# A change to a kernel

A Trainium2 kernel in Tile for eight cores. Each change is traced through the code before it is run; then its result is given, and at the end why.

## The inputs

From the reference program:

~~~python
D_MODEL = 1024
BATCH = 1
SEQ = 1024
DEPTH = 1
ATTN_HEADS = 8
ATTN_HEAD_DIM = 64
ATTN_V_DIM = 2 * ATTN_HEAD_DIM
ATTN_WIDTH = ATTN_HEADS * 2 * ATTN_HEAD_DIM
Q_BLOCK = 128
CONV_WIDTH = 512
CONV_K = 3
POOL_WINDOWS = (2, 4, 8, 16)
POOL_GROUP = 128
POOL_WIDTH = POOL_GROUP * len(POOL_WINDOWS)
N_BRANCH = 3
D_FF = -(-8 * D_MODEL // (3 * 256)) * 256
EPS = 1e-6
OFF_Q = 0
OFF_K = OFF_Q + ATTN_WIDTH
OFF_V = OFF_K + ATTN_WIDTH
OFF_CB = OFF_V + ATTN_WIDTH
OFF_CC = OFF_CB + CONV_WIDTH
OFF_CH = OFF_CC + CONV_WIDTH
OFF_POOL = OFF_CH + CONV_WIDTH
OFF_GATE = OFF_POOL + POOL_WIDTH
IN_COLS = OFF_GATE + N_BRANCH * D_MODEL
kernel_name = "hybrid_diffattn_conv_pool_gated"
_drawn_inputs = setup_float32
def setup_float32(seed: int = 0) -> dict:
    key = jax.random.key(0)
    ks = jax.random.split(key, 24)
    f32 = jnp.float32
    nrm = lambda k, shape, fan_in: jax.random.normal(k, shape, f32) * fan_in ** -0.5
    gain = lambda k, shape: 1.0 + 0.02 * jax.random.normal(k, shape, f32)
    L, D = DEPTH, D_MODEL
    return {
        "x": jax.random.normal(ks[0], (BATCH, SEQ, D), f32),
        "g_pre_mix": gain(ks[1], (L, D)),
        "w_in": nrm(ks[2], (L, D, IN_COLS), D),
        "b_gate": 0.02 * jax.random.normal(ks[3], (L, N_BRANCH * D), f32),
        "lambda_q1": 0.1 * jax.random.normal(ks[4], (L, ATTN_HEAD_DIM), f32),
        "lambda_k1": 0.1 * jax.random.normal(ks[5], (L, ATTN_HEAD_DIM), f32),
        "lambda_q2": 0.1 * jax.random.normal(ks[6], (L, ATTN_HEAD_DIM), f32),
        "lambda_k2": 0.1 * jax.random.normal(ks[7], (L, ATTN_HEAD_DIM), f32),
        "subln_g": gain(ks[8], (L, ATTN_V_DIM)),
        "w_attn_proj": nrm(ks[9], (L, ATTN_WIDTH, D), ATTN_WIDTH),
        "conv_w": nrm(ks[10], (L, CONV_K, CONV_WIDTH), CONV_K),
        "w_conv_proj": nrm(ks[11], (L, CONV_WIDTH, D), CONV_WIDTH),
        "pool_w": nrm(ks[12], (L, len(POOL_WINDOWS), POOL_GROUP, POOL_GROUP), POOL_GROUP),
        "pool_scale": 1.0 + 0.1 * jax.random.normal(ks[13], (L, POOL_WIDTH), f32),
        "w_pool_proj": nrm(ks[14], (L, POOL_WIDTH, D), POOL_WIDTH),
        "w_out": nrm(ks[15], (L, D, D), D),
        "g_post_mix": gain(ks[16], (L, D)),
        "g_pre_ffn": gain(ks[17], (L, D)),
        "w_gate_up": nrm(ks[18], (L, D, 2 * D_FF), D),
        "w_down": nrm(ks[19], (L, D_FF, D), D_FF),
        "g_post_ffn": gain(ks[20], (L, D)),
    }
def setup_float32(seed=0):
    import zlib
    import numpy as np
    out = dict(_drawn_inputs(seed))
    spreads = {}
    factors = {'b_gate': 8.0,
     'lambda_k1': 4.161,
     'lambda_q2': 4.429,
     'subln_g': 6.254,
     'g_post_mix': 3.472,
     'g_pre_ffn': 3.462,
     'g_post_ffn': 18.538,
     'pool_scale': 2.692}
    for name, (base, spread) in spreads.items():
        noise = np.random.default_rng([zlib.crc32(name.encode()), seed]).standard_normal(out[name].shape)
        drawn = base * np.exp(spread * noise) if base else spread * noise
        out[name] = __import__('jax').numpy.asarray(drawn.astype(out[name].dtype))
    for name, factor in factors.items():
        out[name] = (out[name] * factor).astype(out[name].dtype)
    return out
def setup_inputs():
    return {k: jnp.asarray(v).astype(jnp.bfloat16) for k, v in setup_float32(0).items()}
~~~

## The kernel

This version passes the check below. Parts that the changes do not touch are left out, as marked.

~~~python
import numpy as np
from concourse import mybir
import concourse.bass as bass
from concourse.libnrt import PhysicalAddress, get_dma_mask_from_physical, logical_to_physical_core_id
BF = mybir.dt.bfloat16
F32 = mybir.dt.float32
AF = mybir.ActivationFunctionType
ALU = mybir.AluOpType
AX = mybir.AxisListType
ET = mybir.EngineType
G8 = [list(range(8))]
EPS = 1e-6
NEG = -30000.0
OFF_Q, OFF_K, OFF_V = 0, 1024, 2048
OFF_CB, OFF_CC, OFF_CH, OFF_POOL, OFF_GATE = 3072, 3584, 4096, 4608, 5120
DFF = 2816
KB = 1024
PIECES = ((0, 384), (384, 256), (640, 256), (896, 128))
def input_shard_spec():
    return {}
def _bands():
    bf = mybir.dt.np(BF)
    t = np.zeros((8, 128, 8, 128), np.float64)
    a = np.arange(128)
    dist = a[None, :] - a[:, None]
    for r in range(8):
        w = 2 ** (r // 2 + 1)
# ... lines 28 to 32 left out
        t[r, :, 5] = (dist + 128 < w) / w
        first = ((dist >= 0) & (dist < w)) / np.minimum(a + 1, w)[None, :] - (dist == 0)
        t[r, :, 6] = first.astype(bf).astype(np.float64)
        t[r, :, 7] = first - t[r, :, 6]
    return t.astype(bf)
def kernel(tc, ins, outs):
    nc = tc.nc
    out = outs[0]
    sync, act, dve, pool, pe = nc.sync, nc.scalar, nc.vector, nc.gpsimd, nc.tensor
    btab = nc.inline_tensor(_bands(), name="band_table")
    w_in = ins["w_in"][0]
    x_in = ins["x"][0]
    pid = sync.partition_id()
    with (
        tc.sbuf_pool(name="big", bufs=1) as big,
        tc.sbuf_pool(name="mix", bufs=1) as mix,
        tc.sbuf_pool(name="con", bufs=1) as con,
        tc.sbuf_pool(name="tmp", bufs=2) as tmp,
        tc.psum_pool(name="ps", bufs=1) as psp,
        tc.manual_schedule(),
    ):
        def bt(shape, dt, name, off):
            return big.tile(shape, dt, name=name, offset=off)
        def mt(shape, dt, name, off, **kw):
            return mix.tile(shape, dt, name=name, offset=off, **kw)
        def ps1(shape=(128, 512), dt=F32):
            return psp.tile(list(shape), dt, name="b1", tag="b1", bufs=4)
        def pso(dt=F32):
            return ps1((128, 128), dt)[:]
        def ps2():
            return psp.tile([128, 1024], F32, name="b2", tag="b2", bufs=2)
        xsh = [bt([128, 4, 1024], BF, f"xs{h}", 8 * h * KB) for h in range(2)]
        xs = lambda i: xsh[i // 4][:, i % 4, :]
        xT = bt([128, 8, 1024], BF, "xT", 16 * KB)
        wi = bt([128, 8, 1024], BF, "wi", 32 * KB)
        wap = bt([128, 8, 1024], BF, "wap", 48 * KB)
        wcp = bt([128, 4, 1024], BF, "wcp", 64 * KB)
        wpp = bt([128, 4, 1024], BF, "wpp", 72 * KB)
        wo = bt([128, 8, 1024], BF, "wo", 80 * KB)
        guf = [bt([128, 8, 2, 512], BF, f"gu{b}", (96 + 16 * b) * KB) for b in range(3)]
        T = 144
        def ld_x(i):
            sync.dma_start(out=xs(i), in_=x_in[i * 128:(i + 1) * 128, :])
        def ld_w(dst0, n, src0, mul):
            sync.dma_start(
                out=wi[:, :, dst0:dst0 + n],
                in_=w_in[:, bass.ds(pid * mul + src0, n)].rearrange("(k p) n -> p k n", p=128),
            )
        quad = con.tile([128, 128], F32, name="quad")
        rows = con.tile([32, 128], BF, name="rows")
        R_GPRE, R_GFFN, R_PSC, R_BG, R_SUB, R_LAM = 0, 8, 16, 20, 23, 24
        zero = con.tile([128, 128], BF, name="zero")
        dve.memset(zero[:], 0.0)
        pool.memset(rows[:], 0.0)
        ident = con.tile([128, 128], BF, name="ident")
        maskn = con.tile([128, 128], BF, name="maskn")
        pool.memset(ident[:], 0.0)
        pool.affine_select(out=ident[:], in_=ident[:], compare_op=ALU.not_equal, fill=1.0,
                           base=0, pattern=[[-1, 128]], channel_multiplier=1)
        ones = con.tile([128, 128], F32, name="ones")
        pool.memset(ones[:], 1.0)
        pool.memset(maskn[:], 0.0)
        pool.affine_select(out=maskn[:], in_=maskn[:], compare_op=ALU.is_ge, fill=NEG,
                           base=0, pattern=[[-1, 128]], channel_multiplier=1)
        mhalf = con.tile([128, 1], F32, name="mhalf")
        pool.memset(mhalf[:], -0.5)
        epst = con.tile([128, 1], F32, name="epst")
        pool.memset(epst[:], EPS)
        pool.memset(quad[:], 0.0)
        for k in range(-3, 4):
            pool.affine_select(out=quad[:], in_=quad[:], compare_op=ALU.not_equal, fill=1.0,
                               base=32 * k, pattern=[[-1, 128]], channel_multiplier=1)
        identS = con.tile([128, 128], BF, name="identS")
        maskS = con.tile([128, 128], BF, name="maskS")
        pool.memset(identS[:], 0.0)
        pool.memset(maskS[:], 0.0)
        for k in (64, -64):
            pool.affine_select(out=identS[:], in_=identS[:], compare_op=ALU.not_equal, fill=1.0,
                               base=k, pattern=[[-1, 128]], channel_multiplier=1)
        for h in range(2):
            r = slice(64 * h, 64 * h + 64)
            pool.affine_select(out=maskS[r, :], in_=maskS[r, :], compare_op=ALU.is_ge, fill=NEG,
                               base=0 if h else 64, pattern=[[-1, 128]], channel_multiplier=1)
        def row(r, src, n=1, w=128):
            sync.dma_start(out=rows[r:r + n, 0:w], in_=src)
        vec = lambda nm: ins[nm][0].rearrange("(c p) -> c p", p=128)
        ld_x(0)
        row(R_GPRE, vec("g_pre_mix"), 8)
        for i in range(1, 4):
            ld_x(i)
        ld_w(0, 128, OFF_Q, 128)
        ld_w(128, 128, OFF_K, 128)
        row(R_SUB, ins["subln_g"][0:1, :])
        row(R_BG, ins["b_gate"][0].rearrange("(c p) -> c p", p=1024)[:, bass.ds(pid * 128, 128)], 3)
        ld_w(256, 128, OFF_V, 128)
        row(R_LAM, ins["lambda_q1"][0:1, :], 1, 64)
        row(R_LAM + 1, ins["lambda_k1"][0:1, :], 1, 64)
        ld_x(4)
        row(R_LAM + 2, ins["lambda_q2"][0:1, :], 1, 64)
        row(R_LAM + 3, ins["lambda_k2"][0:1, :], 1, 64)
        ld_x(5)
        row(R_PSC, vec("pool_scale"), 4)
        row(R_GFFN, vec("g_pre_ffn"), 8)
        ld_x(6)
        ld_w(384, 64, OFF_CB, 64)
        ld_w(448, 64, OFF_POOL, 64)
        ld_w(512, 64, OFF_CC, 64)
        ld_w(576, 64, OFF_CH, 64)
        ld_x(7)
        cwb = con.tile([128, 3, 64], BF, name="cwb")
        sync.dma_start(out=cwb[:], in_=ins["conv_w"][0:1, :, bass.ds(pid * 64, 64)].to_broadcast([128, 3, 64]))
        for b in (1, 2, 0):
            ld_w(640 + 128 * b, 128, OFF_GATE + 1024 * b, 128)
        bands = mt([128, 8, 128], BF, "bands", 23 * KB)
        sync.dma_start(out=bands[:], in_=btab[bass.ds(pid, 1), :, :, :].rearrange("o p a b -> (o p) a b"))
        xown = con.tile([128, 1024], BF, name="xown")
        gpm = con.tile([128, 1024], BF, name="gpm")
        gpf = con.tile([128, 256], BF, name="gpf")
        poolw = mt([128, 4, 128], BF, "poolw", 25 * KB)
        sync.dma_start(out=xown[:], in_=x_in[bass.ds(pid * 128, 128), :])
        sync.dma_start(out=poolw[:], in_=ins["pool_w"][0].rearrange("g c d -> c g d"))
        sync.dma_start(out=wcp[:], in_=ins["w_conv_proj"][0].rearrange("(k p) n -> p k n", p=128))
        sync.dma_start(out=wpp[:], in_=ins["w_pool_proj"][0].rearrange("(k p) n -> p k n", p=128))
        for nm_, t_ in (("w_attn_proj", wap), ("w_out", wo)):
            for hf_ in range(2):
                sync.dma_start(out=t_[:, hf_ * 4:(hf_ + 1) * 4, :],
                               in_=ins[nm_][0][hf_ * 512:(hf_ + 1) * 512, :].rearrange("(k p) n -> p k n", p=128))
        sync.dma_start(out=gpm[:], in_=ins["g_post_mix"][0:1, :].to_broadcast([128, 1024]))
        for q in range(4):
            sync.dma_start(out=gpf[q * 32:(q + 1) * 32, :], in_=ins["g_post_ffn"][0:1, q * 256:(q + 1) * 256].to_broadcast([32, 256]))
        wgu = ins["w_gate_up"][0]
        def ld_gu(t, b, us=(0, 1), ks=((0, 8),)):
            n = min(512, DFF - b * 512)
            for u in us:
                for k0, k1 in ks:
                    sync.dma_start(out=t[:, k0:k1, u, :n],
                                   in_=wgu[k0 * 128:k1 * 128, u * DFF + b * 512:u * DFF + b * 512 + n].rearrange("(k p) n -> p k n", p=128))
        ld_gu(guf[0], 0)
        def rstd_of(dst, ss):
            pool.tensor_scalar(out=dst, in0=ss, scalar1=EPS, scalar2=None, op0=ALU.add)
            pool.tensor_tensor(out=dst, in0=dst, in1=mhalf[:].to_broadcast(list(dst.shape)), op=ALU.pow)
        cols = con.tile([128, 32], F32, name="cols")
        gpre = cols[:, R_GPRE:R_GPRE + 8]
        gffn = cols[:, R_GFFN:R_GFFN + 8]
        psc = cols[:, R_PSC:R_PSC + 4]
        bgh = con.tile([128, 3], F32, name="bgh")
        subs = con.tile([128, 1], F32, name="subs")
        nlam = con.tile([128, 1], F32, name="nlam")
        gprec = con.tile([128, 8], F32, name="gprec")
        def warm(cnt, one=False):
            p = ps1() if one else ps2()
            for n in range(cnt):
                pe.matmul(p[:, 0:128], zero[:], zero[:], start=True, stop=True)
        def small_g():
            p = psp.tile([128, 2048], BF, name="b2", tag="b2", bufs=2)
            pe.transpose(p[:, 0:8], rows[0:8, :], ident[0:8, 0:8])
            dve.tensor_copy(out=gprec[:], in_=p[:, 0:8])
        lp = con.tile([64, 2], F32, name="lp")
        def small_rest():
            p = ps1((128, 32), BF)
            pe.transpose(p[:], rows[:], ident[0:32, 0:32])
            dve.tensor_copy(out=cols[:], in_=p[:])
            for j in range(2):
                pool.tensor_tensor(out=lp[:, j:j + 1], in0=cols[0:64, R_LAM + 2 * j:R_LAM + 2 * j + 1],
                                   in1=cols[0:64, R_LAM + 2 * j + 1:R_LAM + 2 * j + 2], op=ALU.mult)
        def small_lam():
            p = ps1((128, 2))
            pe.matmul(p[:], ones[0:64, :], lp[:], start=True, stop=True)
            lexp = con.tile([128, 2], F32, name="lexp")
            act.activation(out=lexp[:], in_=p[:], func=AF.Exp)
            dve.scalar_tensor_tensor(out=nlam[:], in0=lexp[:, 1:2], scalar=-0.2, in1=lexp[:, 0:1], op0=ALU.add, op1=ALU.subtract)
            dve.tensor_scalar(out=subs[:], in0=cols[:, R_SUB:R_SUB + 1], scalar1=0.8, scalar2=None, op0=ALU.mult)
            dve.tensor_scalar(out=bgh[:], in0=cols[:, R_BG:R_BG + 3], scalar1=0.5, scalar2=None, op0=ALU.mult)
        xss = con.tile([128, 8], F32, name="xss")
        xr = con.tile([128, 8], F32, name="xr")
        xs3b = con.tile([128, 1], F32, name="xs3b")
        Rb = bt([128, 512], F32, "Rb", 4 * KB)
        dg = bt([128, 8, 128], BF, "dg", 6 * KB)
        xhl = con.tile([128, 8], F32, name="xhl")
        xhb = con.tile([128, 4], BF, name="xhb")
        onesb = con.tile([128, 128], BF, name="onesb")
        pool.memset(onesb[:], 1.0)
        def junk_of(eng, w=1024):
            n = "ja" if eng is act else "jd"
            return tmp.tile([128, 1024], BF, name=n, tag=n, bufs=1)[:, :w]
        def sq(i, eng):
            junk = junk_of(eng)
            if eng is act:
                act.activation(out=junk, in_=xs(i), func=AF.Square, scale=1.0 / 32, accum_out=xss[:, i:i + 1])
            else:
                dve.scalar_tensor_tensor(out=junk, in0=xs(i), scalar=1.0 / 1024, in1=xs(i),
                                         op0=ALU.mult, op1=ALU.mult, accum_out=xss[:, i:i + 1])
        def rs4(h):
            s = slice(4 * h, 4 * h + 4)
            rstd_of(xr[:, s], xss[:, s])
        def xfirst():
            pts = [ps1((128, 1024), BF) for _ in range(4)]
            for i in range(4):
                for c in range(8):
                    pe.transpose(pts[c // 2][:, (c % 2) * 512 + i * 128:(c % 2) * 512 + (i + 1) * 128], xs(i)[:, c * 128:(c + 1) * 128], ident[:])
                if i < 3:
                    sq(i, dve if i % 2 else act)
            hv = slice(0, 512), slice(512, 1024)
            act.activation(out=junk_of(act, 512), in_=xs(3)[:, hv[0]], func=AF.Square, scale=1.0 / 32, accum_out=xss[:, 3:4])
            dve.scalar_tensor_tensor(out=junk_of(dve, 512), in0=xs(3)[:, hv[1]], scalar=1.0 / 1024, in1=xs(3)[:, hv[1]],
                                     op0=ALU.mult, op1=ALU.mult, accum_out=xs3b[:])
            pool.tensor_tensor(out=xss[:, 3:4], in0=xss[:, 3:4], in1=xs3b[:], op=ALU.add)
            rs4(0)
            for c in (0, 4, 1, 5, 2, 6, 3, 7):
                src = pts[c // 2][:, (c % 2) * 512:(c % 2) * 512 + 512]
                if c < 4:
                    dve.tensor_scalar(out=xT[:, c, 0:512], in0=src, scalar1=gprec[:, c:c + 1], scalar2=None, op0=ALU.mult)
                else:
                    act.activation(out=xT[:, c, 0:512], in_=src, func=AF.Copy, scale=gprec[:, c:c + 1])
        def rmm():
            dve.tensor_copy(out=xhb[:], in_=xr[:, 0:4])
            for i in range(4):
                dve.tensor_scalar(out=dg[:, i, :], in0=ident[:], scalar1=xr[:, i:i + 1], scalar2=None, op0=ALU.mult)
            dve.tensor_tensor(out=xhl[:, 0:4], in0=xr[:, 0:4], in1=xhb[:], op=ALU.subtract)
            for i in range(4):
                dve.tensor_scalar(out=dg[:, 4 + i, :], in0=ident[:], scalar1=xhl[:, i:i + 1], scalar2=None, op0=ALU.mult)
            p = ps1()
            for i in range(2):
                pe.matmul(p[:], onesb[:], dg[:, 4 * i:4 * i + 4, :].rearrange("p a b -> p (a b)"), start=(i == 0), stop=(i == 1))
            act.copy(out=Rb[:], in_=p[:])
        def xnorm1():
            rs4(1)
        def xscale1():
            act.activation(out=xs(7), in_=xs(7), func=AF.Copy, scale=xr[:, 7:8])
            for i in range(4, 7):
                dve.tensor_scalar(out=xs(i), in0=xs(i), scalar1=xr[:, i:i + 1], scalar2=None, op0=ALU.mult)
        def xtrans1(c0, c1):
            for c in range(c0, c1, 2):
                pt = ps1((128, 1024), BF) if c < 6 else psp.tile([128, 2048], BF, name="b2", tag="b2", bufs=2)
                for cc_ in range(2):
                    for j in range(4):
                        pe.transpose(pt[:, (4 * cc_ + j) * 128:(4 * cc_ + j + 1) * 128], xsh[1][:, j, (c + cc_) * 128:(c + cc_ + 1) * 128], ident[:])
                for cc_ in range(2):
                    d = xT[:, c + cc_, 512:1024]
                    sr = pt[:, cc_ * 512:(cc_ + 1) * 512]
                    if c % 4 == 0:
                        dve.tensor_scalar(out=d, in0=sr, scalar1=gprec[:, c + cc_:c + cc_ + 1], scalar2=None, op0=ALU.mult)
                    else:
                        act.activation(out=d, in_=sr, func=AF.Copy, scale=gprec[:, c + cc_:c + cc_ + 1])
        qT = bt([128, 1024], BF, "qT", (T + 0) * KB)
        kT = bt([128, 1024], BF, "kT", (T + 2) * KB)
        V = bt([128, 8, 128], BF, "V", (T + 4) * KB)
        def proj_T(col, h, two=False):
            p = ps2()[:, 0:512] if two else ps1()
            for n, k in enumerate((0, 4, 1, 5, 2, 6, 3, 7)):
                pe.matmul(p[:], wi[:, k, col:col + 128], xT[:, k, h * 512:(h + 1) * 512], start=(n == 0), stop=(n == 7))
            return p
        def qk(h, col, dst):
            p = proj_T(col, h)
            d = dst[:, h * 512:(h + 1) * 512]
            if h == 0:
                return lambda: dve.scalar_tensor_tensor(out=d, in0=p[:], scalar=1.0 if col else 0.125, in1=Rb[:], op0=ALU.mult, op1=ALU.mult)
            if col:
                dve.tensor_copy(out=d, in_=p[:])
            else:
                act.activation(out=d, in_=p[:], func=AF.Copy, scale=0.125)
        def v_(h):
            p = ps1()
            for j in range(4):
                s = 4 * h + j
                for k in range(8):
                    pe.matmul(p[:, j * 128:(j + 1) * 128], xT[:, k, s * 128:(s + 1) * 128], wi[:, k, 256:384],
                              start=(k == 0), stop=(k == 7))
            if h:
                act.copy(out=V[:, 4:8, :], in_=p[:].rearrange("p (a b) -> p a b", a=4))
                return
            def evac():
                for j in range(4):
                    act.activation(out=V[:, j, :], in_=p[:, j * 128:(j + 1) * 128], func=AF.Copy, scale=xr[:, j:j + 1])
            return evac
        GP = bt([128, 8, 128], BF, "GP", 0)
        Uc = bt([128, 8, 64], F32, "Uc", 2 * KB)
        UW = bt([128, 3, 8, 64], BF, "UW", 8 * KB)
        cps = bt([128, 8, 128], BF, "cps", 11 * KB)
        ucs = []
        def uc():
            for f in ucs:
                f()
            ucs.clear()
        def cp(h, b, two=False, late=False):
            p = ps2()[:, 0:512] if two else ps1()
            for j in range(2):
                s = 4 * h + 2 * b + j
                for k in range(8):
                    pe.matmul(p[:, j * 256:(j + 1) * 256], xT[:, k, s * 128:(s + 1) * 128], wi[:, k, 384:640],
                              start=(k == 0), stop=(k == 7))
            hc = tmp.tile([128, 2, 64], F32, name="hc")
            s0 = 4 * h + 2 * b
            pv = p[:].rearrange("p (a b) -> p a b", a=2)
            if h:
                act.copy(out=GP[:, s0:s0 + 2, :], in_=pv[:, :, 0:128])
                act.copy(out=hc[:], in_=pv[:, :, 192:256])
                dve.tensor_tensor(out=Uc[:, s0:s0 + 2, :], in0=pv[:, :, 128:192], in1=hc[:], op=ALU.mult)
            else:
                for j in range(2):
                    r = xr[:, s0 + j:s0 + j + 1]
                    act.activation(out=GP[:, s0 + j, :], in_=pv[:, j, 0:128], func=AF.Copy, scale=r)
                    act.activation(out=hc[:, j, :], in_=pv[:, j, 192:256], func=AF.Copy, scale=r)
                def umul():
                    for j in range(2):
                        r = xr[:, s0 + j:s0 + j + 1]
                        dve.scalar_tensor_tensor(out=Uc[:, s0 + j, :], in0=pv[:, j, 128:192], scalar=r, in1=hc[:, j, :],
                                                 op0=ALU.mult, op1=ALU.mult)
                ucs.append(umul)
                if not late:
                    uc()
        def taps(*js):
            for j in js:
                pool.tensor_tensor(out=UW[:, j], in0=Uc[:], in1=cwb[:, j:j + 1, :].to_broadcast([128, 8, 64]), op=ALU.mult)
        def convpool(mid):
            f = lambda t: t.rearrange("p a b -> p (a b)")
            p = ps1()
            pe.matmul(p[:, 0:64], bands[:, 6, :], GP[:, 0, 64:128], start=True, stop=False)
            pe.matmul(p[:, 0:64], bands[:, 7, :], GP[:, 0, 64:128], start=False, stop=True)
            p3 = p[:].rearrange("p (a b) -> p a b", a=8)
            pe.matmul(p3[:, 1:8, :], bands[:, 4, :], GP[:, 1:8, 64:128], start=True, stop=False)
            pe.matmul(p3[:, 1:8, :], bands[:, 5, :], GP[:, 0:7, 64:128], start=False, stop=True)
            act.copy(out=cps[:, :, 64:128], in_=p3)
            mid()
            p = ps1()
            pe.matmul(p[:], bands[:, 0, :], f(UW[:, 1]), start=True, stop=False)
            pe.matmul(p[:], bands[:, 1, :], f(UW[:, 0]), start=False, stop=False)
            pe.matmul(p[:, 64:], bands[:, 2, :], f(UW[:, 1, 0:7]), start=False, stop=False)
            pe.matmul(p[:, 64:], bands[:, 3, :], f(UW[:, 0, 0:7]), start=False, stop=False)
            pe.matmul(p[:], ident[:], f(UW[:, 2]), start=False, stop=True)
            dve.tensor_tensor(out=cps[:, :, 0:64], in0=p[:].rearrange("p (a b) -> p a b", a=8), in1=GP[:, :, 0:64], op=ALU.mult)
        ats = bt([128, 8, 128], BF, "ats", (T + 14) * KB)
        atr = mt([128, 8, 128], BF, "atr", 13 * KB)
        cpr = mt([128, 2, 512], BF, "cpr", 15 * KB)
        gts = mt([128, 3, 8, 128], BF, "gts", 0)
        gt2 = mt([128, 8, 2, 128], BF, "gt2", 17 * KB)
        gta = mt([128, 8, 128], BF, "gta", 21 * KB)
        def gate(h, g, two=False, late=False):
            p = proj_T(640 + g * 128, h, two)
            def ev():
                t = tmp.tile([128, 512], F32, name="gt", tag="f32s", bufs=2)
                if h == 0:
                    dve.tensor_tensor(out=t[:], in0=p[:], in1=Rb[:], op=ALU.mult)
                act.activation(out=t[:], in_=p[:] if h else t[:], func=AF.Tanh, scale=0.5, bias=bgh[:, g:g + 1])
                fins.append(lambda: dve.tensor_scalar(out=gts[:, g, 4 * h:4 * h + 4, :].rearrange("p a b -> p (a b)"), in0=t[:],
                                                      scalar1=0.5, scalar2=0.5, op0=ALU.mult, op1=ALU.add))
            return ev if late else ev()
        fins = []
        def fin():
            for f in fins:
                f()
            fins.clear()
        st_ = {}
        def S(i):
            W = (i + 1) * 128
            if i < 4:
                s = ps2()
                sc = [s[:, 0:W], s[:, 512:512 + W]]
            else:
                sc = [ps2()[:, 0:W] for _ in range(2)]
            for c in range(2):
                for n0 in range(0, W, 512):
                    n = min(512, W - n0)
                    pe.matmul(sc[c][:, n0:n0 + n], qT[c * 64:(c + 1) * 64, i * 128:W], kT[c * 64:(c + 1) * 64, n0:n0 + n],
                              start=True, stop=(n0 + n < W))
            for e in range(2):
                for c in range(2):
                    r = slice(c * 64, c * 64 + 64)
                    pe.matmul(sc[c][:, i * 128:W], (identS if e else ident)[r, :], (maskS if e else maskn)[r, :], start=False, stop=(e == 1))
            nm = tmp.tile([128, 2], F32, name="nm")
            ll = tmp.tile([128, 2], F32, name="ll")
            if i < 4:
                dve.tensor_reduce(out=nm[:], in_=s[:].rearrange("p (c w) -> p c w", c=2)[:, :, 0:W], axis=AX.X, op=ALU.max, negate=True)
            Ps = []
            for c in range(2):
                if i >= 4:
                    dve.tensor_reduce(out=nm[:, c:c + 1], in_=sc[c], axis=AX.X, op=ALU.max, negate=True)
                P = big.tile([128, 1024], BF, name=f"P{c}", tag=f"P{c}", offset=(T + 6 + 4 * c) * KB, bufs=2)
                act.activation(out=P[:, :W], in_=sc[c], func=AF.Exp, bias=nm[:, c:c + 1], accum_out=ll[:, c:c + 1])
                Ps.append(P)
            st_[i] = (Ps, ll)
        def DD(i):
            Ps, ll = st_[i]
            W = (i + 1) * 128
            rr = tmp.tile([128, 1], F32, name="rr")
            dve.reciprocal(out=rr[:], in_=ll[:, 1:2])
            cf = tmp.tile([128, 1], F32, name="cf")
            dve.tensor_scalar(out=cf[:], in0=ll[:, 0:1], scalar1=rr[:], scalar2=nlam[:], op0=ALU.mult, op1=ALU.mult)
            dve.scalar_tensor_tensor(out=Ps[0][:, :W], in0=Ps[1][:, :W], scalar=cf[:], in1=Ps[0][:, :W], op0=ALU.mult, op1=ALU.add)
            le = tmp.tile([128, 1], F32, name="le", tag="le", bufs=4)
            pool.tensor_scalar(out=le[:], in0=ll[:, 0:1], scalar1=ll[:, 0:1], scalar2=EPS, op0=ALU.mult, op1=ALU.mult)
            st_[i] = (Ps[0], le)
        def PT(i):
            Pd, le = st_[i]
            PTt = mix.tile([128, 8, 128], BF, name="PT", tag="PT", offset=6 * KB, bufs=2)
            st_[i] = (PTt, le)
            p = ps1((128, 1024), BF)
            for j in range(i + 1):
                pe.transpose(p[:, j * 128:(j + 1) * 128], Pd[:, j * 128:(j + 1) * 128], ident[:])
            d = PTt[:].rearrange("p a b -> p (a b)")
            W = (i + 1) * 128
            if i in (2, 5):
                act.copy(out=d[:, :W], in_=p[:, :W])
            else:
                dve.tensor_copy(out=d[:, :W], in_=p[:, :W])
        def PV(i):
            PTt, le = st_[i]
            o = pso()
            for j in range(i + 1):
                pe.matmul(o, PTt[:, j, :], V[:, j, :], start=(j == 0), stop=(j == i))
            oj = tmp.tile([128, 128], F32, name="oj")
            oc = tmp.tile([128, 128], F32, name="oc")
            dve.tensor_copy(out=oc[:], in_=o)
            os_ = tmp.tile([128, 1], F32, name="os")
            orr = tmp.tile([128, 1], F32, name="orr")
            act.activation(out=oj[:], in_=oc[:], func=AF.Square, scale=float(128 ** -0.5), accum_out=os_[:])
            pool.tensor_tensor(out=orr[:], in0=os_[:], in1=le[:], op=ALU.add)
            pool.tensor_tensor(out=orr[:], in0=orr[:], in1=mhalf[:], op=ALU.pow)
            st_[i] = (oc[:], orr)
        def yn(i):
            o, orr = st_[i]
            y = tmp.tile([128, 128], BF, name="y")
            dve.tensor_scalar(out=y[:], in0=o, scalar1=orr[:], scalar2=None, op0=ALU.mult)
            st_[i] = y
        def Y(i):
            yt = pso(BF)
            pe.transpose(yt, st_[i][:], ident[:])
            act.activation(out=ats[:, i, :], in_=yt, func=AF.Copy, scale=subs[:])
        st = con.tile([128, 16], F32, name="st")
        cc2 = mt([128, 4, 128], BF, "cc2", 10 * KB)
        pp2 = mt([128, 4, 128], BF, "pp2", 11 * KB)
        pq = mt([128, 4, 128], BF, "pq", 12 * KB)
        v3 = lambda t: t.rearrange("p (a b) -> p a b", b=128)
        m1 = mt([128, 1024], F32, "m1", 23 * KB)
        m2 = mt([128, 1024], F32, "m2", 0)
        mT = mt([128, 8, 128], BF, "mT", 4 * KB)
        def projD(wt, yt, nk, use, two=False, hs=(0, 1)):
            for h in hs:
                p = ps2()[:, 0:512] if two else ps1()
                for d in range(4):
                    for k in range(nk):
                        pe.matmul(p[:, d * 128:(d + 1) * 128], wt[:, k, (4 * h + d) * 128:(4 * h + d + 1) * 128], yt[:, k, :],
                                  start=(k == 0), stop=(k == nk - 1))
                use(h, p)
        def cptrans_a():
            for dst, lo in ((pp2, 64), (cc2, 0)):
                p = ps1((128, 512), BF)
                for j in range(4):
                    pe.transpose(p[:, j * 128:(j + 1) * 128], cpr[:, lo // 64, j * 128:(j + 1) * 128], ident[:])
                if lo:
                    act.copy(out=dst[:].rearrange("p a b -> p (a b)"), in_=p[:])
                else:
                    dve.tensor_copy(out=dst[:].rearrange("p a b -> p (a b)"), in_=p[:])
        def cptrans_b():
            p = ps1()
            for g in range(4):
                pe.matmul(p[:, g * 128:(g + 1) * 128], poolw[:, g, :], pp2[:, g, :], start=True, stop=True)
            dve.tensor_tensor(out=pq[:], in0=v3(p[:]), in1=psc.rearrange("p (a o) -> p a o", o=1).to_broadcast([128, 4, 128]), op=ALU.mult)
        def cproj(h, two=False):
            lates = []
            def use(h, p):
                late = lambda: mul(h, p)
                lates.append(late) if two else late()
            def mul(h, p):
                dve.tensor_tensor(out=v3(m1[:])[:, 4 * h:4 * h + 4], in0=v3(p[:]), in1=gt2[:, 4 * h:4 + 4 * h, 0, :], op=ALU.mult)
            projD(wcp, cc2, 4, use, two, hs=(h,))
            return lates[0] if two else None
        def pproj(h):
            def use(h, p):
                sl = slice(512 * h, 512 * h + 512)
                dve.tensor_tensor(out=v3(m2[:])[:, 4 * h:4 * h + 4], in0=v3(p[:]), in1=gt2[:, 4 * h:4 + 4 * h, 1, :], op=ALU.mult)
                pool.tensor_tensor(out=m1[:, sl], in0=m1[:, sl], in1=m2[:, sl], op=ALU.add)
            projD(wpp, pq, 4, use, hs=(h,))
        with tc.collective(replica_groups=G8, shared_outs=[cpr[:], atr[:], gt2[:], gta[:]], sems=4) as cc:
            warm(20)
            small_g()
            xfirst()
            fq = qk(0, 0, qT)
            rmm()
            sq(4, dve)
            sq(5, dve)
            fq()
            sq(6, act)
            qk(0, 128, kT)()
            small_rest()
            v_(0)()
            S(0); S(1); sq(7, dve); small_lam(); xnorm1(); DD(0); DD(1)
            cp(0, 0, late=True); xscale1(); cp(0, 1, True, late=True); PT(0); uc(); PT(1); xtrans1(0, 4); PV(0)
            xtrans1(4, 8); S(2); PV(1); yn(0); DD(2); qk(1, 0, qT); Y(0)
            act.activation(out=junk_of(act), in_=xown[:], func=AF.Square, scale=1.0 / 32, accum_out=st[:, 0:1])
            S(3); yn(1); qk(1, 128, kT); PT(2); DD(3); v_(1); Y(1); PV(2)
            S(7); yn(2); cp(1, 0); PT(3); cp(1, 1); taps(1, 0); DD(7); Y(2); PV(3); taps(2)
            S(6); g = gate(0, 1, late=True); PT(7); yn(3); g(); gate(1, 1); PV(7); DD(6); Y(3); S(5); convpool(lambda: None); fin()
            inc = cc.remote_dma_broadcast_einops(cpr[:].rearrange("p t (r c) -> p t r c", r=8), cps[:].rearrange("p s (t c) -> p s t c", t=2),
                                                 remote_sem=cc.sems[0], rearrange="R p S t c -> S p t R c")
            cc.wait_inc(cc.sems[0], inc, acquire=[cpr[:]])
            act.copy(out=guf[1][0:1, 0, 0, 0:1], in_=cps[0:1, 7, 64:65])
            ld_gu(guf[1], 1)
            ld_gu(guf[2], 2, (1,), ((0, 4),))
            yn(7); PT(6); DD(5); gate(0, 2); Y(7); PV(6)
            S(4); yn(6); fin(); gate(1, 2); PT(5); DD(4); gate(0, 0); Y(6); PV(5)
            PT(4); fin()
            inc = cc.remote_dma_broadcast_einops(gt2[:], gts[:, 1:3], remote_sem=cc.sems[3], rearrange="R p g S c -> S p R g c")
            cc.wait_inc(cc.sems[3], inc, acquire=[gt2[:]])
            act.copy(out=guf[2][0:1, 4, 1, 0:1], in_=gts[0:1, 1, 0, 0:1])
            ld_gu(guf[2], 2, (1,), ((4, 8),))
            yn(5); cptrans_a(); gate(1, 0, True); PV(4); cptrans_b(); fin(); Y(5)
            lates = [cproj(0, True), cproj(1, True)]
            yn(4); Y(4)
            gul = [bt([128, 8, 2, 512 if b < 2 else 256], BF, f"gu{3 + b}", 16 * b * KB) for b in range(3)]
            act.copy(out=guf[2][0:1, 0, 0, 0:1], in_=ats[0:1, 4, 0:1])
            ld_gu(guf[2], 2, (0,))
            act.activation(out=st[:, 8:9], in_=epst[:], func=AF.Sqrt)
            inc = cc.remote_dma_broadcast_einops(atr[:], ats[:], remote_sem=cc.sems[1], rearrange="R p S c -> S p R c")
            cc.wait_inc(cc.sems[1], inc, acquire=[atr[:]])
            inc = cc.remote_dma_broadcast_einops(gta[:], gts[:, 0], remote_sem=cc.sems[2], rearrange="R p S c -> S p R c")
            cc.wait_inc(cc.sems[2], inc, acquire=[gta[:]])
            for f in lates:
                f()
# ... lines 552 to 555 left out
        gus = guf + gul
        wd = [bt([128, 4, 1024], BF, f"wd{k}", (48 + 8 * k) * KB) for k in (2, 3, 0, 1)]
        wd.append(bt([128, 4, 1024], BF, "wd4", 80 * KB))
        wd.append(bt([128, 2, 1024], BF, "wd5", 88 * KB))
        for k in range(6):
            n = 4 if k < 5 else 2
            sync.dma_start(out=wd[k][:], in_=ins["w_down"][0][k * 512:k * 512 + n * 128, :].rearrange("(k p) n -> p k n", p=128))
        def use(h, p):
            for q in range(2):
                g = slice(4 * h + 2 * q, 4 * h + 2 * q + 2)
                dve.tensor_tensor(out=v3(m2[:])[:, g], in0=v3(p)[:, 2 * q:2 * q + 2], in1=gta[:, g, :], op=ALU.mult)
            for q in range(2):
                s = slice(512 * h + 256 * q, 512 * h + 256 * q + 256)
                g = slice(4 * h + 2 * q, 4 * h + 2 * q + 2)
                dve.tensor_tensor(out=mT[:, g, :].rearrange("p a b -> p (a b)"), in0=m1[:, s], in1=m2[:, s], op=ALU.add)
        projD(wap, atr, 8, use, True, hs=(0,))
        projD(wap, atr, 8, use, True, hs=(1,))
        mg = mt([128, 1024], BF, "mg", 10 * KB)
        hT = mt([128, 8, 128], BF, "hT", 8 * KB)
        sx = con.tile([128, 3, 5], F32, name="sx")
        pool.memset(sx[:], 0.0)
        pool.memset(sx[:, 0, 0:1], EPS)
        sm = con.tile([128, 4], F32, name="sm")
        D1 = mt([128, 128], BF, "D1", 6 * KB)
# ... lines 580 to 582 left out
        NP = len(PIECES)
        wops = [None] * NP
        two = (True, False, True, True)
        def wout(n, k0=0, k1=8):
            lo, w = PIECES[n]
            if k0 == 0:
                wops[n] = ps2()[:, 0:512] if two[n] else ps1()
            for k in range(k0, k1):
                pe.matmul(wops[n][:, :w], mT[:, k, :], wo[:, k, lo:lo + w], start=(k == 0), stop=(k == 7))
        def wsq(n):
            lo, w = PIECES[n]
            act.activation(out=junk_of(act, w), in_=wops[n][:, :w], func=AF.Square, scale=1.0 / 32, accum_out=sx[:, 0, n + 1:n + 2])
        def wmg(n):
            lo, w = PIECES[n]
            dve.tensor_tensor(out=mg[:, lo:lo + w], in0=wops[n][:, :w], in1=gpm[:, lo:lo + w], op=ALU.mult)
        def wxg(n):
            lo, w = PIECES[n]
            s = slice(lo, lo + w)
            dve.scalar_tensor_tensor(out=junk_of(dve, w), in0=mg[:, s], scalar=2.0 / 1024, in1=xown[:, s], op0=ALU.mult, op1=ALU.mult,
                                     accum_out=sx[:, 2, n + 1:n + 2])
        def wsm(n):
            lo, w = PIECES[n]
            act.activation(out=junk_of(act, w), in_=mg[:, lo:lo + w], func=AF.Square, scale=1.0 / 32, accum_out=sx[:, 1, n + 1:n + 2])
# ... lines 606 to 656 left out
        def resid(n):
            g, q = n // 4, n % 4
            gs, qs = slice(g * 32, (g + 1) * 32), slice(q * 256, (q + 1) * 256)
            dve.scalar_tensor_tensor(out=xm4[q * 32:(q + 1) * 32, g, :], in0=mg[gs, qs], scalar=r1[gs], in1=xown[gs, qs], op0=ALU.mult, op1=ALU.add)
        hf = mt([128, 22, 128], BF, "hf", 17 * KB)
        for b in range(6):
# ... lines 663 to 688 left out
            t = tmp.tile([128, 512], F32, name="ft", tag="f32s", bufs=2)
# ... lines 690 to 695 left out
            t2 = tmp.tile([128, 512], F32, name="ft2", tag="f32s", bufs=2)
# ... lines 697 to 705 left out
        ss = con.tile([128, 9], F32, name="ss")
        oall = [bt([128, 8, 256], BF, f"oall{g}", (96 + 4 * g) * KB) for g in range(4)]
        oview = out[0].rearrange("(r g s) (q c) -> g q s r c", r=8, g=4, q=4)
        def norm_a(g):
            sg = ps2()
            pe.matmul(sg[:, 0:1], quad[:], ss[:, g:g + 1], start=True, stop=True)
            act.activation(out=ss[:, 5 + g:6 + g], in_=sg[:, 0:1], func=AF.Sqrt, bias=epst[:])
            dve.reciprocal(out=ss[:, 5 + g:6 + g], in_=ss[:, 5 + g:6 + g])
            dve.scalar_tensor_tensor(out=ob[:, g, :], in0=fg[:, g, :], scalar=ss[:, 5 + g:6 + g], in1=xm4[:, g, :], op0=ALU.mult, op1=ALU.add)
        def send(cc, g):
            for arm in tc.SwitchCoreId([ET.Pool, ET.SP], n=128):
                first = arm.logical - arm.logical % 8
# ... lines 718 to 723 left out
                if rank == 0:
                    cc.wait_inc(cc.sems[g], sum(bin(m).count("1") for m in masks), acquire=[oall[g][:]])
                    for q in range(4):
                        sync.dma_start(out=oview[g, q], in_=oall[g][q * 32:(q + 1) * 32, :, :])
        with tc.collective(replica_groups=G8, shared_outs=[o[:] for o in oall], sems=4) as cc:
            def down(g, p, f0, f1):
                for f in range(f0, f1):
                    for q in range(4):
                        pe.matmul(p[q * 32:(q + 1) * 32, 0:256], hf[:, f, g * 32:(g + 1) * 32],
                                  wd[f // 4][:, f % 4, q * 256:(q + 1) * 256], start=(f == 0), stop=(f == 21))
            def close(g, p):
                act.activation(out=junk_of(act, 256), in_=p[:, 0:256], func=AF.Square, scale=1.0 / 32, accum_out=ss[:, g:g + 1])
                dve.tensor_tensor(out=fg[:, g, :], in0=p[:, 0:256], in1=gpf[:], op=ALU.mult)
# ... lines 737 to 756 left out
~~~

## The check

Each version is built for the chip and then run in the instruction-level simulator with its race detector on. The run must end, and the outputs must be finite and agree with the reference within bounds. A version can fail by a data race, a semaphore race, a deadlock, NaN or inf, wrong values, a read of memory that it has not written, or a refusal by the build. The simulator fills memory that was never written with NaN and refuses most reads of bytes that still belong to an earlier tile. Tile gives a tile its slot at its first write; tiles of one tag take their slots in the order in which the code first writes them, while other ready work may be reordered; a deadlock over slots is found when the kernel is built. The race detector takes semaphore waits and drains, with what follows from them, as order. Queue order serves between TensorE's matmuls and transposes, except in the row-tile case below; on another engine it does not order a compute instruction's write after an earlier compute instruction's read, whatever the distance. It also counts as data races, when nothing orders them, two engines on one PSUM bank and 32-partition quadrant, reads included; two matmuls from different row tiles of one tiling mode into one bank and quadrant; and two Pool instructions in which different Q7 cores both read or both write the same 16 partitions, the cores being counted from each operand's start partition. A wait on an engine's compute instruction covers its earlier compute instructions. Most reads of SBUF or PSUM bytes last written under another tensor's name are refused, padding included.

## Change 1, to the kernel above

~~~diff
--- before.py
+++ after.py
@@ -61,9 +61,14 @@
             return ps1((128, 128), dt)[:]
         def ps2():
             return psp.tile([128, 1024], F32, name="b2", tag="b2", bufs=2)
-        xsh = [bt([128, 4, 1024], BF, f"xs{h}", 8 * h * KB) for h in range(2)]
-        xs = lambda i: xsh[i // 4][:, i % 4, :]
-        xT = bt([128, 8, 1024], BF, "xT", 16 * KB)
+        x0 = bt([128, 4, 1024], BF, "xs0", 0)
+        xs = lambda i: x0[:, i, :]
+        xT = bt([128, 8, 512], BF, "xT", 16 * KB)
+        xg = bt([128, 8, 4, 128], BF, "xg", 8 * KB)
+        xo2 = bt([128, 1024], BF, "xo2", 24 * KB)
+        xm2 = bt([128, 4, 128], BF, "xm2", 26 * KB)
+        xTm = lambda k, h: xg[:, k // 4 * 4:k // 4 * 4 + 4, k % 4, :] if h else xT[:, k, :]
+        xTl = lambda k, s: xg[:, s - 4 + k // 4 * 4, k % 4, :] if s > 3 else xT[:, k, s * 128:(s + 1) * 128]
         wi = bt([128, 8, 1024], BF, "wi", 32 * KB)
         wap = bt([128, 8, 1024], BF, "wap", 48 * KB)
         wcp = bt([128, 4, 1024], BF, "wcp", 64 * KB)
@@ -80,7 +85,7 @@
             )
         quad = con.tile([128, 128], F32, name="quad")
         rows = con.tile([32, 128], BF, name="rows")
-        R_GPRE, R_GFFN, R_PSC, R_BG, R_SUB, R_LAM = 0, 8, 16, 20, 23, 24
+        R_GPRE, R_GFFN, R_PSC, R_BG, R_SUB, R_LAM, R_GPRE2 = 0, 8, 16, 20, 23, 24, 28
         zero = con.tile([128, 128], BF, name="zero")
         dve.memset(zero[:], 0.0)
         pool.memset(rows[:], 0.0)
@@ -120,25 +125,25 @@
         row(R_GPRE, vec("g_pre_mix"), 8)
         for i in range(1, 4):
             ld_x(i)
+        row(R_GPRE2, ins["g_pre_mix"][0].rearrange("(c p) -> c p", p=128)[bass.ds((pid // 4) * 4, 4), :], 4)
         ld_w(0, 128, OFF_Q, 128)
-        ld_w(128, 128, OFF_K, 128)
+        for e in range(2):
+            sync.dma_start(out=xo2[:, e * 512:(e + 1) * 512],
+                           in_=x_in[bass.ds((pid % 4) * 128 + 512, 128), bass.ds((pid // 4) * 512 if e == 0 else 512 - (pid // 4) * 512, 512)])
         row(R_SUB, ins["subln_g"][0:1, :])
         row(R_BG, ins["b_gate"][0].rearrange("(c p) -> c p", p=1024)[:, bass.ds(pid * 128, 128)], 3)
-        ld_w(256, 128, OFF_V, 128)
+        ld_w(128, 128, OFF_K, 128)
         row(R_LAM, ins["lambda_q1"][0:1, :], 1, 64)
         row(R_LAM + 1, ins["lambda_k1"][0:1, :], 1, 64)
-        ld_x(4)
         row(R_LAM + 2, ins["lambda_q2"][0:1, :], 1, 64)
         row(R_LAM + 3, ins["lambda_k2"][0:1, :], 1, 64)
-        ld_x(5)
         row(R_PSC, vec("pool_scale"), 4)
         row(R_GFFN, vec("g_pre_ffn"), 8)
-        ld_x(6)
+        ld_w(256, 128, OFF_V, 128)
         ld_w(384, 64, OFF_CB, 64)
         ld_w(448, 64, OFF_POOL, 64)
         ld_w(512, 64, OFF_CC, 64)
         ld_w(576, 64, OFF_CH, 64)
-        ld_x(7)
         cwb = con.tile([128, 3, 64], BF, name="cwb")
         sync.dma_start(out=cwb[:], in_=ins["conv_w"][0:1, :, bass.ds(pid * 64, 64)].to_broadcast([128, 3, 64]))
         for b in (1, 2, 0):
@@ -255,32 +260,29 @@
             for i in range(2):
                 pe.matmul(p[:], onesb[:], dg[:, 4 * i:4 * i + 4, :].rearrange("p a b -> p (a b)"), start=(i == 0), stop=(i == 1))
             act.copy(out=Rb[:], in_=p[:])
-        def xnorm1():
-            rs4(1)
-        def xscale1():
-            act.activation(out=xs(7), in_=xs(7), func=AF.Copy, scale=xr[:, 7:8])
-            for i in range(4, 7):
-                dve.tensor_scalar(out=xs(i), in0=xs(i), scalar1=xr[:, i:i + 1], scalar2=None, op0=ALU.mult)
-        def xtrans1(c0, c1):
-            for c in range(c0, c1, 2):
-                pt = ps1((128, 1024), BF) if c < 6 else psp.tile([128, 2048], BF, name="b2", tag="b2", bufs=2)
-                for cc_ in range(2):
-                    for j in range(4):
-                        pe.transpose(pt[:, (4 * cc_ + j) * 128:(4 * cc_ + j + 1) * 128], xsh[1][:, j, (c + cc_) * 128:(c + cc_ + 1) * 128], ident[:])
-                for cc_ in range(2):
-                    d = xT[:, c + cc_, 512:1024]
-                    sr = pt[:, cc_ * 512:(cc_ + 1) * 512]
-                    if c % 4 == 0:
-                        dve.tensor_scalar(out=d, in0=sr, scalar1=gprec[:, c + cc_:c + cc_ + 1], scalar2=None, op0=ALU.mult)
-                    else:
-                        act.activation(out=d, in_=sr, func=AF.Copy, scale=gprec[:, c + cc_:c + cc_ + 1])
+        so = con.tile([128, 2], F32, name="so")
+        def xo_norm():
+            dve.scalar_tensor_tensor(out=junk_of(dve), in0=xo2[:], scalar=1.0 / 1024, in1=xo2[:],
+                                     op0=ALU.mult, op1=ALU.mult, accum_out=so[:, 0:1])
+            pool.tensor_scalar(out=so[:, 1:2], in0=so[:, 0:1], scalar1=EPS, scalar2=None, op0=ALU.add)
+            pool.tensor_tensor(out=so[:, 1:2], in0=so[:, 1:2], in1=mhalf[:], op=ALU.pow)
+            dve.tensor_scalar(out=xo2[:, 0:512], in0=xo2[:, 0:512], scalar1=so[:, 1:2], scalar2=None, op0=ALU.mult)
+        def xo_send():
+            pt = psp.tile([128, 2048], BF, name="b2", tag="b2", bufs=2)
+            for c in range(4):
+                pe.transpose(pt[:, c * 128:(c + 1) * 128], xo2[:, c * 128:(c + 1) * 128], ident[:])
+            dve.tensor_tensor(out=xm2[:], in0=pt[:, 0:512].rearrange("p (a b) -> p a b", a=4), op=ALU.mult,
+                              in1=cols[:, R_GPRE2:R_GPRE2 + 4].rearrange("p (a o) -> p a o", o=1).to_broadcast([128, 4, 128]))
+            inc = cc.remote_dma_broadcast_einops(xg[:].rearrange("p r c n -> p r (c n)"), xm2[:].rearrange("p c n -> p (c n)"),
+                                                 remote_sem=cc.sems[4], repeat="R p f -> S p R f")
+            cc.wait_inc(cc.sems[4], inc, acquire=[xg[:]])
         qT = bt([128, 1024], BF, "qT", (T + 0) * KB)
         kT = bt([128, 1024], BF, "kT", (T + 2) * KB)
         V = bt([128, 8, 128], BF, "V", (T + 4) * KB)
         def proj_T(col, h, two=False):
             p = ps2()[:, 0:512] if two else ps1()
             for n, k in enumerate((0, 4, 1, 5, 2, 6, 3, 7)):
-                pe.matmul(p[:], wi[:, k, col:col + 128], xT[:, k, h * 512:(h + 1) * 512], start=(n == 0), stop=(n == 7))
+                pe.matmul(p[:].rearrange("p (r a) -> p r a", r=4) if h else p[:], wi[:, k, col:col + 128], xTm(k, h), start=(n == 0), stop=(n == 7))
             return p
         def qk(h, col, dst):
             p = proj_T(col, h)
@@ -296,7 +298,7 @@
             for j in range(4):
                 s = 4 * h + j
                 for k in range(8):
-                    pe.matmul(p[:, j * 128:(j + 1) * 128], xT[:, k, s * 128:(s + 1) * 128], wi[:, k, 256:384],
+                    pe.matmul(p[:, j * 128:(j + 1) * 128], xTl(k, s), wi[:, k, 256:384],
                               start=(k == 0), stop=(k == 7))
             if h:
                 act.copy(out=V[:, 4:8, :], in_=p[:].rearrange("p (a b) -> p a b", a=4))
@@ -319,7 +321,7 @@
             for j in range(2):
                 s = 4 * h + 2 * b + j
                 for k in range(8):
-                    pe.matmul(p[:, j * 256:(j + 1) * 256], xT[:, k, s * 128:(s + 1) * 128], wi[:, k, 384:640],
+                    pe.matmul(p[:, j * 256:(j + 1) * 256], xTl(k, s), wi[:, k, 384:640],
                               start=(k == 0), stop=(k == 7))
             hc = tmp.tile([128, 2, 64], F32, name="hc")
             s0 = 4 * h + 2 * b
@@ -503,24 +505,24 @@
                 dve.tensor_tensor(out=v3(m2[:])[:, 4 * h:4 * h + 4], in0=v3(p[:]), in1=gt2[:, 4 * h:4 + 4 * h, 1, :], op=ALU.mult)
                 pool.tensor_tensor(out=m1[:, sl], in0=m1[:, sl], in1=m2[:, sl], op=ALU.add)
             projD(wpp, pq, 4, use, hs=(h,))
-        with tc.collective(replica_groups=G8, shared_outs=[cpr[:], atr[:], gt2[:], gta[:]], sems=4) as cc:
+        with tc.collective(replica_groups=G8, shared_outs=[xg[:], cpr[:], atr[:], gt2[:], gta[:]], sems=5) as cc:
             warm(20)
             small_g()
             xfirst()
             fq = qk(0, 0, qT)
+            xo_norm()
+            fk = qk(0, 128, kT)
+            small_rest()
             rmm()
-            sq(4, dve)
-            sq(5, dve)
+            xo_send()
             fq()
-            sq(6, act)
-            qk(0, 128, kT)()
-            small_rest()
+            fk()
             v_(0)()
-            S(0); S(1); sq(7, dve); small_lam(); xnorm1(); DD(0); DD(1)
-            cp(0, 0, late=True); xscale1(); cp(0, 1, True, late=True); PT(0); uc(); PT(1); xtrans1(0, 4); PV(0)
-            xtrans1(4, 8); S(2); PV(1); yn(0); DD(2); qk(1, 0, qT); Y(0)
+            S(0); S(1); small_lam(); DD(0); DD(1)
+            cp(0, 0, late=True); PT(0); S(2); cp(0, 1, True, late=True); uc(); PT(1); PV(0)
+            DD(2); S(3); PV(1); yn(0); PT(2); DD(3); qk(1, 0, qT); Y(0)
             act.activation(out=junk_of(act), in_=xown[:], func=AF.Square, scale=1.0 / 32, accum_out=st[:, 0:1])
-            S(3); yn(1); qk(1, 128, kT); PT(2); DD(3); v_(1); Y(1); PV(2)
+            yn(1); qk(1, 128, kT); v_(1); Y(1); PV(2)
             S(7); yn(2); cp(1, 0); PT(3); cp(1, 1); taps(1, 0); DD(7); Y(2); PV(3); taps(2)
             S(6); g = gate(0, 1, late=True); PT(7); yn(3); g(); gate(1, 1); PV(7); DD(6); Y(3); S(5); convpool(lambda: None); fin()
             inc = cc.remote_dma_broadcast_einops(cpr[:].rearrange("p t (r c) -> p t r c", r=8), cps[:].rearrange("p s (t c) -> p s t c", t=2),
~~~

### Trace

1. The diff, hunk by hunk.
- Buffers: `xs0` at 0 to 8 KiB stays as `x0`. `xs1` (8 to 16 KiB) goes. `xT` shrinks to `[128, 8, 512]`, 16 to 24 KiB. New: `xg` at 8 KiB, `xo2` at 24 KiB, `xm2` at 26 KiB, and the index helpers `xTm` and `xTl`.
- Rows: `R_GPRE2 = 28`.
- Loads: four rows into `rows[28:32]`, two column halves into `xo2`; `ld_x(4..7)` go, and the K and V loads move.
- `xnorm1`, `xscale1`, `xtrans1` become `xo_norm` and `xo_send`, with `so`, one `b2` tile, `cc.sems[4]` and a wait acquiring `xg`.
- `proj_T`, `v_`, `cp` read `xTm` or `xTl`.
- The collective gets `xg[:]` and `sems=5`; the head of the schedule is reordered.

2. Rows and columns. `R_LAM` covers 24 to 27, so 28 to 31 are free in the 32-row tile. `small_rest` transposes all 32 rows into `cols`, and it stands before `xo_send`, which reads `cols[:, 28:32]`. The first `pool.memset(rows[:], 0.0)` precedes the loads. The writer is there.

3. Which token data lands where? Rank r loads tokens `(r % 4)*128 + 512`, with its own column half first. Rank 0: columns 0 to 511, then 512 to 1023. Rank 5: tokens 640 to 767, columns 512 to 1023, then `512 - 512 = 0`. The sum of squares sees both halves, 1024 columns; only the first half is scaled and sent. Gains come from rows `(r//4)*4`, giving chunks 4 to 7 for rank 5. On the reader, `xTm(k=0, 1)` is `xg[:, 0:4, 0, :]` and `xTm(7, 1)` is `xg[:, 4:8, 3, :]`: four ranks of 128 tokens, matching the `p (r a)` output with r=4. `xTl(5, s=6)` is `xg[:, 6, 1, :]`, rank 6, tokens 768 to 895. The values are the right ones.

4. New operands. Four transposes write 512 bf16 columns, 1 KiB, of one bank. The DVE `tensor_tensor` takes one PSUM input and `cols` from SBUF. Pool touches only `so` and `mhalf`, both SBUF. These accesses are legal for their engines.

5. Do the reordered tags stall? In `b1`, `fq` and `fk` hold two tiles, `small_rest` a third and `rmm` the fourth; `Rb` is written before `fq()` and `fk()`, and `v_(0)` can reuse an earlier slot. For tag `P0` (2 bufs), `S(2)` follows `PT(0)` and `S(3)` follows `PT(1)`. For tag `PT`, `PT(2)` follows `PV(0)`, and `PT(3)` follows `PV(1)`. For `oc`, `PV(2)` follows `yn(0)`. `ll` of `S(2)` follows `DD(0)`. Each reuse has its release earlier in code order.

6. What else lives in the bytes of the new buffers? `xg` is 8 × 4 × 128 × 2 = 8192 bytes per partition, so 8 to 16 KiB. Unchanged lines of the same pool:
`UW = bt([128, 3, 8, 64], BF, "UW", 8 * KB)`: 3 × 8 × 64 × 2 = 3072 bytes, 8 to 11 KiB.
`cps = bt([128, 8, 128], BF, "cps", 11 * KB)`: 2048 bytes, 11 to 13 KiB.
Both lie inside `xg`: ranks 0 to 2 under `UW`, ranks 3 and 4 under `cps`. Formerly they lay over `xs1`, whose last reads were in `xtrans1`, well before `taps`. `Rb` and `dg` (4 to 8 KiB) lie over `x0`, last read in `xfirst`. `GP` and `Uc` (0 to 4 KiB) also follow it.

7. Is `xg` dead before `UW` is first written? The first write is in `taps(1, 0)`, on the line with `S(7)`:
`pool.tensor_tensor(out=UW[:, j], in0=Uc[:], ...)`.
The h=1 readers of `xg` are `qk(1,0)`, `qk(1,128)`, `v_(1)`, `cp(1,0)`, `cp(1,1)`, all before it, and `gate(1, 1)` on the next line, then `gate(1, 2)` after the first broadcast and `gate(1, 0, True)` after the second. Each runs `proj_T(640 + g*128, 1)`, which reads all of `xg` through `xTm(k, 1)`. Formerly these read `xT[:, k, 512:1024]` at 16 to 32 KiB, which `UW` did not touch. So `xg` is still needed by three gates when `UW` wants its bytes.

8. Does the write go ahead, with a refused read afterwards, or does it wait? A tile gets its slot at its first write, once the tile holding the bytes is released, and a release depends on all accessors. The printed code shows that later accessors count. The `wd` loads are written before `projD(wap, ...)`; `wd[2]` and `wd[3]` sit at 48 and 56 KiB, over `wap`, which those later projections still read. The load must therefore wait for readers that come later in the code. Likewise `UW` must wait for `gate(1, 0, True)`.

9. Follow that wait.
- Pool: `UW[:, 1]` waits for the release of `xg`.
- Release of `xg`: needs the matmuls of `gate(1, 1)`, `gate(1, 2)` and `gate(1, 0)`.
- PE: `convpool` comes before `gate(1, 2)` under `tc.manual_schedule()`, and contains `pe.matmul(p[:], bands[:, 0, :], f(UW[:, 1]), ...)`, which needs `UW`.

Even if PE work could move, `gate(1, 2)` takes a `b1` tile whose first write must follow that of `convpool`'s second `b1` tile, and this first write is the matmul on `UW[:, 1]`. Also, `gate(1, 0)`'s output is in a `b2` tile, but `gate(1, 2)` alone suffices for the cycle: `UW` → `xg` release → `gate(1, 2)` → `convpool` → `UW`.

10. `cps` repeats it. `act.copy(out=cps[:, :, 64:128], in_=p3)` in `convpool` waits for the same release. The broadcast of `cps` and its Activation copy stand behind it, while later gate evacuations are on Activation too. This is a second knot of the same kind.

11. Remaining places. `gul` at 0 to 32 KiB lies over `xg`, `xo2` and `xm2`, but is loaded after the gates in code order and only has to wait. The part of the first collective after `lates` is partly left out; `send` and `_bands` are partly left out and do not enter the cycle. `repeat=` and a fifth semaphore show no conflict in printed lines.

12. Weighing. The data arithmetic of the exchange is sound; the fault is placement: `UW` and `cps` share bytes with `xg` while `xg` has three gate reads ahead. The cycle of step 9 is certain and independent of timing, and it should be found when slots are assigned at build. If the slot were handed over early instead, the gates would read `UW` bytes under `xg`'s name, a G failure; the `wd`/`wap` lines speak against that. The forecast is a deadlock.

Verdict before the run: it deadlocks (chance of passing: 3 in 100).

### Result

The version deadlocked.

~~~text
concourse.bass_interp.DeadlockException: Deadlock detected!
Tile UW_255 (needed by I-765, InstTensorTensor from kernel.py::348) is waiting for a slot of tag 'offset=8192 bytes=3072 bufs=1 align_bytes=32' of pool 'big' (bufs=1); live tiles on the bytes of that tag's free slots: xg_115.
If tiles on the same bytes must be live at the same time, give one of them other bytes, for example with offset= or a larger ring window.
Core 0, ins I-766, InstTensorTensor from kernel.py::348 deadlocked waiting for instruction I-765, InstTensorTensor from kernel.py::348 to start in instruction I-766
Core 0, ins I-773, InstTensorScalarPtr from kernel.py::425 deadlocked waiting for instruction I-766, InstTensorTensor from kernel.py::348 to start in instruction I-773
Core 0, ins I-788, InstTensorTensor from kernel.py::451 deadlocked waiting for instruction I-773, InstTensorScalarPtr from kernel.py::425 to start in instruction I-788
Core 0, ins I-789, InstTensorTensor from kernel.py::452 deadlocked waiting for instruction I-788, InstTensorTensor from kernel.py::451 to complete in instruction I-789
Core 0, ins I-790, InstTensorTensor from kernel.py::348 deadlocked waiting for instruction I-789, InstTensorTensor from kernel.py::452 to start in instruction I-790
Core 0, ins I-830, InstTensorScalarPtr from kernel.py::457 deadlocked waiting for instruction I-789, InstTensorTensor from kernel.py::452 to complete in instruction I-830
Core 0, ins I-832, InstTensorTensor from kernel.py::377 deadlocked waiting for instruction I-830, InstTensorScalarPtr from kernel.py::457 to start in instruction I-832
Core 0, ins I-833, InstActivation from kernel.py::378 deadlocked waiting for instruction I-832, InstTensorTensor from kernel.py::377 to complete in instruction I-833
Core 0, ins I-844, InstActivation from kernel.py::378 deadlocked waiting for instruction I-832, InstTensorTensor from kernel.py::377 to start in instruction I-844
Core 0, ins I-844, InstActivation from kernel.py
~~~

## Trying a fix

Steps 6 to 9 found this: UW_255 (I-765, line 348, offset 8192, 3072 bytes) waits for xg_115, which later gates read. Step 10 adds cps. Both need bytes outside xg; of the 32 KiB before wi, 27 to 32 KiB is unused and fits 3 + 2.

~~~diff
--- before.py
+++ after.py
@@ -310,6 +310,6 @@
         GP = bt([128, 8, 128], BF, "GP", 0)
         Uc = bt([128, 8, 64], F32, "Uc", 2 * KB)
-        UW = bt([128, 3, 8, 64], BF, "UW", 8 * KB)
-        cps = bt([128, 8, 128], BF, "cps", 11 * KB)
+        UW = bt([128, 3, 8, 64], BF, "UW", 27 * KB)
+        cps = bt([128, 8, 128], BF, "cps", 30 * KB)
         ucs = []
         def uc():
~~~

UW takes 27 to 30 KiB and cps 30 to 32 KiB, after xm2 and before wi, so taps and convpool no longer wait for the gates. The pool does not grow. The second tile of gul now covers both, but it already lies over xT, and the readers of UW and cps come earlier in the code. The remaining risk is a fault in the new exchange or the reordered head that the deadlock hid; the slot reuses recounted in step 5 hold. Chance of passing: 83 in 100.

The patched version passed the check.

The run confirms that the two moves suffice; neither was tested alone, and the patched version was not run on a chip. The patch cures the fault for the check: `UW` and `cps` share no bytes with `xg`, and the exchange stays whole. It gives up only the spare 5 KiB below `wi`. Every printed reader of the two comes before the line that makes `gul`, and so before its loads; that the left-out lines hold no later reader is likely but not shown.

## Why change 1 failed

The rule that decides is in Tile's slot handling, and the message shows it at work: a tile's first write waits until the tiles on its bytes are released, and a release waits for every accessor, those written later included.

Before the change the h=1 gates read `xT` at 16 to 32 KiB, and the bytes at 8 KiB held `xs1`, whose last reads in `xtrans1` came before `taps(1, 0)`.

On a chip. The build stops while the instructions are being ordered, so no program exists and nothing reaches a chip.

The trace in hindsight. Steps 6 to 9 decided it. The message settles step 8's question of waiting against a refused read. Its printed part runs through Pool instructions into VectorE and ScalarE ones and stops before the closing link, which the code supplies.

Step 11 is false where it says "`gul` at 0 to 32 KiB". The three tiles take 16, 16 and 8 KiB from offsets 0, 16 and 32 KiB, so they end at 40 KiB. The verdict does not use this.

Step 10's second knot on `cps` does not appear in the printed message. The overlap behind it is real in the failing code, and the patched version moves `cps` away too.

To carry over. When a change gives a fixed-offset buffer a new place, list every later tile at an overlapping offset and check that no access of the new buffer waits for that tile's first write, directly or through other instructions and tiles.
